# A change to a kernel

A Trainium2 kernel in raw Bass. Each change is traced through the code before it is run; then its result is given, and at the end why.

## The inputs

From the reference program:

~~~python
D_MODEL = 1024
BATCH = 1
SEQ = 256
DEPTH = 1
SC_WIDTH = D_MODEL // 4
SC_GROUPS = 4
SC_KERNEL = 3
SB_HEAD_DIM = 64
SB_HEADS = (D_MODEL // 4) // SB_HEAD_DIM
SB_WIDTH = SB_HEADS * SB_HEAD_DIM
SB_BLOCK = 128
SSM_INNER = D_MODEL // 2
SSM_HEAD_DIM = 64
SSM_HEADS = SSM_INNER // SSM_HEAD_DIM
SSM_GROUPS = 2
SSM_STATE = 64
SSM_CONV = 4
SSM_CHUNK = 256
SSM_CONV_DIM = SSM_INNER + 2 * SSM_GROUPS * SSM_STATE
N_BRANCH = 3
FFN_HIDDEN = -(-8 * D_MODEL // (3 * 256)) * 256
NORM_EPS = 1e-6
N_MOD = 6
PROJ_SIZES = (SC_WIDTH, SC_WIDTH, SC_WIDTH,
              SB_WIDTH, SB_WIDTH, SB_WIDTH,
              SSM_INNER, SSM_CONV_DIM, SSM_HEADS,
              D_MODEL, D_MODEL, D_MODEL)
IN_PROJ = sum(PROJ_SIZES)
MIX_WIDTH = D_MODEL
ATTN_WIDTH = MIX_WIDTH // 2
POOL_WIDTH = MIX_WIDTH - ATTN_WIDTH
N_HEADS = 8
HEAD_DIM = ATTN_WIDTH // N_HEADS
DILATED_BRANCHES = ((128, 1), (512, 4), (2048, 16))
MAX_SPAN = 2048
Q_BLOCK = 128
POOL_WINDOWS = (2, 4, 8, 16)
def setup_inputs(seed=0):
    out = dict(first_inputs(seed))
    for name, value in second_inputs(seed + 1).items():
        if name != "x":
            out[name + "_2"] = value
    return out
def setup_inputs(seed=0):
    import zlib
    import numpy as np
    out = dict(_drawn_inputs(seed))
    spreads = {}
    factors = {'ssm_conv_b': 8.0,
     'ssm_d': 6.394,
     'ssm_norm_w': 4.662,
     'b_ada_2': 5.412,
     'norm1_g_2': 5.341,
     'pool_scale_2': 3.599,
     'norm2_g_2': 3.697}
    for name, (base, spread) in spreads.items():
        noise = np.random.default_rng([zlib.crc32(name.encode()), seed]).standard_normal(out[name].shape)
        drawn = base * np.exp(spread * noise) if base else spread * noise
        out[name] = __import__('jax').numpy.asarray(drawn.astype(out[name].dtype))
    for name, factor in factors.items():
        out[name] = (out[name] * factor).astype(out[name].dtype)
    return out
~~~

## The kernel

This version passes the check below. Parts that the changes do not touch are left out, as marked.

~~~python
from contextlib import ExitStack
import numpy as np
import concourse.bass as bass
from concourse import mybir
ALU = mybir.AluOpType
ACT = mybir.ActivationFunctionType
F32 = mybir.dt.float32
F32R = mybir.dt.float32r
U32 = mybir.dt.uint32
X = mybir.AxisListType.X
P = 128
D = 1024
T = 256
# ... lines 14 to 17 left out
FB = 22
# ... lines 19 to 26 left out
ORDER = [("xbc", j) for j in range(3)] + [("sc", j) for j in range(3)] + [("qk", 0), ("qk", 1), ("v", 0)]
# ... lines 28 to 35 left out
AT = {name: n for n, name in enumerate(ORDER)}
# ... lines 37 to 46 left out
SMALL = {}
# ... lines 48 to 54 left out
    SMALL[_name] = (_at, _at + _n)
    _at += _n
SMALL_N = _at
def build(nc, stream, mod_w, small, x, band, final_g, expert_u, expert_v, out):
    with ExitStack() as ctx:
# ... lines 60 to 63 left out
        def sem(name):
            return ctx.enter_context(nc.semaphore(name))
# ... lines 66 to 68 left out
        def cut(t, at, *dims):
            n = int(np.prod(dims))
            v = t[:, at:at + n]
            if len(dims) == 2:
                return v.rearrange("p (a b) -> p a b", a=dims[0])
            if len(dims) == 3:
                return v.rearrange("p (a b c) -> p a b c", a=dims[0], b=dims[1])
            return v
# ... lines 77 to 80 left out
        areaA = sb("areaA", 8216)
        areaB = sb("areaB", 9728)
        sm = sb("small", SMALL_N)
# ... lines 84 to 92 left out
        modT = sb("modT", 96)
        cols = sb("cols", 64)
        stat = sb("stat", 64)
        dtb = sb("dtb", 192)
        ps = ctx.enter_context(nc.psum_tensor("ps", [P, 8, 512], F32))
        BM, BX = 2, 7
        B3 = 3
        def c_(name, a=0, b=None):
            lo, hi = SMALL[name]
            return sm[:, lo + a:(hi if b is None else lo + b)]
# ... lines 103 to 117 left out
        xbc = cut(areaA, 1554, 6, T)
# ... lines 119 to 126 left out
        decay = cut(areaB, 3072, 8, 384)
        a_rep = cut(areaB, 6144, 16, P)
        x_tok = cut(areaB, 8192, NT, 512)
        yb = cut(areaB, 9216, 2, T)
        yc = cut(areaB, 0, 4, T)
        ysq = cut(areaB, 1536, 4, T)
# ... lines 133 to 153 left out
        y_acc = [cut(areaA, 4096, D), cut(areaA, 5120, D)]
        y_alt = [cut(areaA, 6144, D), cut(areaA, 7168, D)]
# ... lines 156 to 161 left out
        tr = [cut(mT_flat, 256, NT * TOPK).bitcast(U32), cut(mT_flat, 416, NT * TOPK).bitcast(U32)]
        pos_f = [cut(mT_flat, 288, NT * TOPK), cut(mT_flat, 320, NT * TOPK)]
        pick = [cut(mT_flat, 352, NT * TOPK), cut(mT_flat, 384, NT * TOPK)]
        idx = sb("idx", NT * SLOTS, U32)
        idx_now = sb("idx_now", ROWS, U32)
# ... lines 167 to 173 stand in the diff
        c_silu = sem("c_silu")
        sq_sum, mean_sq, root = sem("sq_sum"), sem("mean_sq"), sem("root")
        xn_ready, x_T, col_ready, hT_act, hT_dve = (sem("xn_ready"), sem("x_T"), sem("col_ready"), sem("hT_act"),
                                                    sem("hT_dve"))
        evac = sem("evac")
        diag_ready, row_mm, row_ready = sem("diag_ready"), sem("row_mm"), sem("row_ready")
# ... lines 180 to 182 left out
        sb_z, sb_log, sb_lk, sb_sum, sb_arg, sb_att, sb_out, sb_y = (
            sem("sb_z"), sem("sb_log"), sem("sb_lk"), sem("sb_sum"), sem("sb_arg"), sem("sb_att"), sem("sb_out"),
            sem("sb_y"))
        acs_mm, dec_arg, dec_exp, xs_T, x_tok_ready, bc_mm, w_ready, y_mm = (
            sem("acs_mm"), sem("dec_arg"), sem("dec_exp"), sem("xs_T"), sem("x_tok_ready"), sem("bc_mm"),
            sem("w_ready"), sem("y_mm"))
        ysq_ready, ysum_mm, yms, yroot, yc_ready, ya_ready = (
            sem("ysq_ready"), sem("ysum_mm"), sem("yms"), sem("yroot"), sem("yc_ready"), sem("ya_ready"))
        merged = sem("merged")
        res_done = sem("res_done")
# ... lines 193 to 217 left out
        class Steps:
            def __init__(self, eng, s):
                self.eng, self.s, self.n = eng, s, 0
            def __call__(self, ins):
                ins.then_inc(self.s, 1)
                self.n += 1
            def wait(self, back=0):
                self.eng.wait_ge(self.s, self.n - back)
# ... lines 226 to 233 stand in the diff
            def load(i, s, split):
                if split:
                    sp.wait_ge(lo_dve, RING * i + (s - RING + 1 - SPLIT0))
                    sp.wait_ge(lo_pool, RING * i + (s - RING + 1 - SPLIT0))
                else:
                    sp.wait_ge(unit_done, RING * i + (s - RING + 1))
                sp.dma_start(slot[s], stream[bass.ds(RING * i + s, 1)].rearrange("o p n -> p (o n)"))\
                    .then_inc(w_in[s], 16)
            edge, edge2 = (SPLIT0 + RING) // RING, (SPLIT0 + SPLITS + RING) // RING
            with sp.Fori(1, edge) as i:
# ... lines 244 to 254 left out
            for t in range(NT):
                sp.wait_ge(out_ready, t + 1)
                sp.dma_start(out[t * P:(t + 1) * P, :], xn[:, t, :]).then_inc(out_done, 16)
            sp.wait_ge(out_done, 16 * NT)
        @block.tensor
        def _(pe):
            mm = nc.tensor.matmul
# ... lines 262 to 271 left out
            def mod_units(*ms):
                for m in ms:
                    pe.wait_ge(mod_summed, m + 1)
                    if m in MOD_READS:
                        pe.wait_ge(mod_read, MOD_READS.index(m) + 1)
                    mod_sum_over_partitions(m)
# ... lines 278 to 302 left out
            def bank_free():
                n = evacs[0]
                evacs[0] += 1
                if n >= 2:
                    pe.wait_ge(evac, n - 1)
                return n % 2
            def proj_T(kind, j):
                w = arrived(kind, j)
                gemm_T(w, bank_free(), hT).then_inc(unit_done, 1)
# ... lines 312 to 326 left out
            def broadcast_row(n):
                for h in range(2):
                    pe.wait_ge(diag_ready, n + 1)
                    if 2 * n + h > 0:
                        pe.wait_ge(row_ready, 2 * n + h)
                    mm(ps[:, BX, :], c_("ones"), diag[:, 512 * h:512 * h + 512], start=True, stop=True)\
                        .then_inc(row_mm, 1)
            def wide(kind, j, lhs, n_from_0=None):
                w = arrived(kind, j)
                bank = B3 + 2 * (j // 2)
                for t in range(NT):
                    for k in range(4):
                        kk = 4 * (j % 2) + k
                        last = mm(ps[:, bank + t, :], lhs[:, kk, t * P:(t + 1) * P], w[:, 512 * k:512 * k + 512],
# ... lines 341 to 348 stand in the diff
            for t in range(NT):
                for k in range(KC):
                    last = mm(ps[:, BX, 8 * t:8 * t + 8], hT[:, k, t * P:(t + 1) * P],
                              c_("w_dt", 8 * k, 8 * k + 8), start=(k == 0), stop=(k == KC - 1))
            last.then_inc(dt_mm, 1)
# ... lines 354 to 363 left out
            last.then_inc(unit_done, 1)
            def sb_scores(h, part, stop):
                r = slice(64 * (h % 2), 64 * (h % 2) + 64)
                q, k = qk[r, h // 2, :], qk[r, 2 + h // 2, :]
                if part == 0:
                    return mm(ps[:, B3 + h, 0:T], k[:, 0:P], q[:, :], start=True, stop=stop)
                return mm(ps[:, B3 + h, T:T + P], k[:, P:T], q[:, P:T], start=True, stop=stop)
            mod_units(8, 9)
            pe.wait_ge(evac, 8)
            for h in range(4):
                sb_scores(h, 0, True)
                last = sb_scores(h, 1, True)
            last.then_inc(sb_z, 1)
            for j in range(2):
                proj_T("z", j)
# ... lines 379 to 387 stand in the diff
                        sb_scores(h, 0, False)
                        mm(ps[:, B3 + h, P:T], c_("ones"), sbl[:, h, T:T + P], start=False, stop=False)
                        mm(ps[:, B3 + h, 0:T], c_("suffix"), sbl[:, h, 0:T], start=False, stop=True)
                        sb_scores(h, 1, False)
                        last = mm(ps[:, B3 + h, T:T + P], c_("suffix"), sbl[:, h, T:T + P], start=False, stop=True)
                    last.then_inc(sb_sum, 1)
                if j == 4:
                    for t in range(NT):
# ... lines 396 to 398 left out
                        for b in range(4):
                            last = nc.tensor.transpose(ps[:, BX, b * P:(b + 1) * P], xbc[:, b, t * P:(t + 1) * P],
                                                       c_("ident"))
                        last.then_inc(xs_T, 1)
                if j == 5:
# ... lines 404 to 408 left out
                    mm(acs[:, 8:16], c_("tri"), dtb[:, 24:32], start=False, stop=True).then_inc(acs_col_mm, 1)
                if j == 6:
                    pe.wait_ge(acs_read, 1)
                    pe.wait_ge(sb_att, 1)
                    pe.wait_ge(evac, 9)
                    for h in range(4):
                        r = slice(64 * (h % 2), 64 * (h % 2) + 64)
                        o = ps[r, BX, (h // 2) * T:(h // 2) * T + T]
                        mm(o, v1[:, 0, 64 * h:64 * h + 64], sba[:, h, 0:T], start=True, stop=True)
                        last = mm(o[:, P:T], v1[:, 1, 64 * h:64 * h + 64], sba[:, h, T:T + P], start=False, stop=True,
                                  skip_group_check=True)
                    last.then_inc(sb_out, 1)
                    pe.wait_ge(a_ready, 2)
                    lo = SMALL["tri"][0]
                    for h in range(8):
                        o = ps[:, B3 + h // 2, (h % 2) * T:(h % 2) * T + T]
                        mm(o, a_rep[:, h, :], sm[:, lo:lo + T], start=True, stop=True)
# ... lines 426 to 455 stand in the diff
                if j >= 2:
                    pe.wait_ge(merged, j - 1)
                w = arrived("br", j)
                banks = (3, 4, 5) if j % 2 == 0 else (6, 7, 0)
                at = 0
                for n, (y, kc) in enumerate(((ya, 2), (yb, 2), (yc, 4))):
                    for b in range(2):
                        for k in range(kc):
                            last = mm(ps[:, banks[n], b * T:(b + 1) * T], w[:, at:at + P], y[:, k, :],
# ... lines 465 to 475 stand in the diff
                gemm3_T(parts("gu", j), bank).then_inc(unit_done, 1)
            def down(w, first, final):
                for f in range(2):
                    for t in range(NT):
                        for n in range(2):
                            cols_f = slice(f * D + 512 * n, f * D + 512 * n + 512)
                            last = mm3(ps[:, B3 + 2 * n + t, :],
                                       [v[:, f, t * P:(t + 1) * P] for v in (hid_h, hid_l)],
                                       [v[:, cols_f] for v in w], first and f == 0, final and f == 1,
                                       skip_group_check=True)
                last.then_inc(unit_done, 1)
# ... lines 487 to 495 left out
            with pe.Fori(2, PAIRS) as i:
# ... lines 497 to 503 left out
                gemm3_T(w, 0).then_inc(unit_done, 1)
# ... lines 505 to 510 left out
                gemm3_T(parts_of(2), 1).then_inc(unit_done, 1)
# ... lines 512 to 514 left out
            pe.wait_ge(res_done, 1)
# ... lines 516 to 519 left out
            for j in range(4):
                w = parts("qk2", j)
                if j >= 2:
                    pe.wait_ge(evac, 23 + j - 1)
                gemm3_T(w, j % 2).then_inc(unit_done, 1)
            for kind, bank in (("v2", B3), ("u2", B3 + 2)):
                for j in range(2):
# ... lines 527 to 532 left out
                    last.then_inc(unit_done, 1)
            def att_scores(b):
                pe.wait_ge(evac, 31)
# ... lines 536 to 555 left out
            def att_values(b):
# ... lines 557 to 559 left out
                else:
                    pe.wait_ge(row_ready, 6)
                for n in range(4):
# ... lines 563 to 566 left out
                    last = mm(o[:, P:T], v2[:, 1, 64 * h:64 * h + 64], pT[:, n, T:384], start=False, stop=True,
                              skip_group_check=True)
                last.then_inc(at_pv, 1)
            att_scores(0)
            pe.wait_ge(band_in, 16)
            for g in range(4):
                o = ps[:, g // 2, (g % 2) * T:(g % 2) * T + T]
                mm(o, u2[:, 0, g * P:(g + 1) * P], band_sb[:, 0, g, :], start=True, stop=True)
                last = mm(o[:, P:T], u2[:, 1, g * P:(g + 1) * P], band_sb[:, 1, g, P:T], start=False, stop=True,
                          skip_group_check=True)
            last.then_inc(pool_mm, 1)
            pe.wait_ge(res_done, 2)
# ... lines 579 to 597 left out
            def sub_scores(h):
                pe.wait_ge(evac, 31 + h + 1)
# ... lines 600 to 607 left out
            for h in range(HEADS):
                w = arrived("wq", h)
                if h >= 2:
                    pe.wait_ge(evac, 31 + h - 1)
                gemm_T(w, h % 2, hT).then_inc(unit_done, 1)
# ... lines 613 to 618 left out
        def _(act):
            step = Steps(act, act_step)
            A = nc.scalar.activation
            def squares(n, source, outs):
                for m, (s, o) in enumerate(zip(source, outs)):
                    A(o, s, ACT.Square, accum_out=stat[:, 8 * (n % 4) + m:8 * (n % 4) + m + 1]).then_inc(sq_sum, 1)
            sq_n = [0]
            def square_root(n, w):
                act.wait_ge(mean_sq, n + 1)
                A(stat[:, 32 + 2 * (n % 8):32 + 2 * (n % 8) + w], stat[:, 48 + 2 * (n % 8):48 + 2 * (n % 8) + w],
                  ACT.Sqrt).then_inc(root, 1)
            def hT_part(n):
                for k in (0, 1, 4, 5):
                    act.wait_ge(x_T, KC // 2 * n + k // 2 + 1)
                    src = ps[:, B3 + k // 2, (k % 2) * T:(k % 2) * T + T]
                    if n < 3:
                        act.wait_ge(col_ready, (1, 3, 4)[n])
                        scale, bias = (cols[:, c + k:c + k + 1] for c in (16 * n, 16 * n + 8))
                        A(hT[:, k, :], src, ACT.Identity, scale=scale, bias=bias).then_inc(hT_act, 1)
                        if n in (1, 2):
                            A(hT_h[:, k, :], src, ACT.Identity, scale=scale, bias=bias).then_inc(hTh_act, 1)
                    else:
                        A(hT[:, k, :], src, ACT.Identity).then_inc(hT_act, 1)
            def copy_out(kind, j, dst, func=ACT.Identity, scale=1.0, bank=0, w=512):
                act.wait_ge(unit_done, DONE(kind, j))
                src = ps[:, bank, :].rearrange("p (b t) -> p b t", b=2)
                A(dst, src, func, scale=scale).then_inc(evac, 1)
            def split_hi(u, i=0):
                act.wait_ge(w_in[u % RING], i * 16 + 16 * (u // RING + 1))
                if u >= SPLIT0 + RING:
                    act.wait_ge(unit_done, i * RING + (u - RING + 1))
                A(w_hi[u % RING], slot[u % RING], ACT.Identity).then_inc(hi_ready, 1)
            def row_copy(n, dst):
# ... lines 652 to 659 stand in the diff
            square_root(0, 2)
            hT_part(0)
            n = 0
            for j in range(3):
                copy_out("xbc", j, xbc_raw[:, 2 * j:2 * j + 2, 3:], bank=n % 2)
# ... lines 665 to 669 left out
            A(dtb[:, 64:80], dtb[:, 48:64], ACT.Exp, scale=-1.0).then_inc(dt_exp, 1)
            act.wait_ge(dt_one, 1)
            A(dtb[:, 96:112], dtb[:, 80:96], ACT.Ln).then_inc(dt_log, 1)
# ... lines 673 to 680 left out
            step.wait()
            step(A(sbl, sbl, ACT.Exp, scale=-1.0))
            step.wait()
            A(sbl, sbl, ACT.Ln, bias=1.0).then_inc(sb_log, 1)
            for b in range(6):
                act.wait_ge(conv_done, b + 1)
                A(xbc[:, b, :], xbc[:, b, :], ACT.Silu, bias=c_("ssm_b", b, b + 1)).then_inc(xbc_ready, 1)
            for j in range(2):
                copy_out("z", j, zg[:, 2 * j:2 * j + 2, :], func=ACT.Silu, bank=n % 2)
                n += 1
            for j in range(12):
                copy_out("gl", j, gates[:, 2 * j:2 * j + 2, :], func=ACT.Sigmoid, bank=n % 2)
                n += 1
                if j == 4:
                    act.wait_ge(sb_arg, 1)
                    A(sba, sba, ACT.Exp).then_inc(sb_att, 1)
# ... lines 697 to 713 stand in the diff
            act.wait_ge(unit_done, DONE("wo", 3))
            squares(1, [ps[:, B3 + b, :] for b in range(4)],
                    [xn[:, b % 2, 512 * (b // 2):512 * (b // 2) + 512] for b in range(4)])
            square_root(1, 2)
            act.wait_ge(res_done, 1)
# ... lines 719 to 722 left out
            for f in range(2):
                act.wait_ge(unit_done, DONE("gu", f))
                A(sg[:, f, :], ps[:, f, 0:T], ACT.Silu).then_inc(silu_done, 1)
                split_hi(SPLIT0 + 3 + f)
            with act.Fori(1, PAIRS) as i:
                for f in range(2):
                    act.wait_ge(unit_done, 3 * i + (AT["gu", 2 + f] - 3 + 1))
                    act.wait_ge(hid_ready, 2 * i + (f - 1))
                    A(sg[:, f, :], ps[:, f, 0:T], ACT.Silu).then_inc(silu_done, 1)
# ... lines 732 to 737 left out
            act.wait_ge(unit_done, DONE("dn", PAIRS - 1))
# ... lines 739 to 741 left out
            act.wait_ge(res_done, 2)
# ... lines 743 to 750 left out
            for kind, dst, bank in (("v2", v2, B3), ("u2", u2, B3 + 2)):
                act.wait_ge(unit_done, DONE(kind, 1))
                for t in range(NT):
                    A(dst[:, t, :], ps[:, bank + t, :], ACT.Identity).then_inc(evac, 1)
# ... lines 755 to 760 left out
            def pT_copy(b):
# ... lines 762 to 764 left out
                A(pT, flat_ps[:, 0:1536].rearrange("p (a b) -> p a b", a=4), ACT.Identity).then_inc(at_pT, 1)
# ... lines 766 to 771 left out
            A(pooled, flat_ps[:, 0:1024].rearrange("p (a b) -> p a b", a=4), ACT.Identity).then_inc(pool_ev, 1)
# ... lines 773 to 786 left out
            act.wait_ge(res_done, 3)
# ... lines 788 to 790 left out
            def gate_exp(h):
                act.wait_ge(top_v, h + 1)
                A(gate_h, gate_h, ACT.Exp).then_inc(top_exp, 1)
            def gelu(h):
                act.wait_ge(row_used, ROWS * (2 * NT * h + NT + 1))
                A(now, now, ACT.Gelu).then_inc(gelu_done, 1)
            for h in range(HEADS + 1):
                if h < HEADS:
                    act.wait_ge(unit_done, DONE("wq", h))
                    if h >= 2:
                        act.wait_ge(s_mm, h - 1)
                    A(qh[:, h % 2, :], ps[:, h % 2, :], ACT.Identity).then_inc(evac, 1)
                if h == 0:
                    row_copy(5, gate_row)
                else:
# ... lines 806 to 808 left out
                    A(score, ps[:, B3 + (h - 1) % 4, :], ACT.Identity).then_inc(s_ready, 1)
# ... lines 810 to 818 left out
            act.wait_ge(res_done, 4)
# ... lines 820 to 822 left out
        def _(pool):
# ... lines 824 to 851 left out
            split_lo(SPLIT0)
            split_lo(SPLIT0 + 1)
            hT_split(1)
            split_lo(SPLIT0 + 2)
            load_mod(26)
# ... lines 857 to 864 stand in the diff
                split_lo(SPLIT0 + 5 - 3, i)
                load_mod(28, i)
# ... lines 867 to 872 stand in the diff
            for u in range(AT["qk2", 2], SPLIT0 + SPLITS):
                split_lo(u)
            pool.wait_ge(row_mm, 12)
            pool.dma_start(final_row[:, :], final_g).then_inc(final_in, 16)
            with pool.Fori(0, HEADS) as i:
# ... lines 878 to 894 left out
        def _(dve):
            V = nc.vector
            step = Steps(dve, dve_step)
            def rstd(n, pieces):
# ... lines 899 to 901 left out
                if pieces == 2:
                    step(V.tensor_tensor(stat[:, 8 * (n % 4) + 4:8 * (n % 4) + 6], src,
                                         stat[:, 8 * (n % 4) + 2:8 * (n % 4) + 4], ALU.add))
                    step.wait()
# ... lines 906 to 911 left out
                step.wait()
# ... lines 913 to 916 left out
            def hT_part(n):
                if n < 3:
                    dve.wait_ge(col_ready, (1, 3, 4)[n])
                for k in (2, 3, 6, 7):
                    dve.wait_ge(x_T, KC // 2 * n + k // 2 + 1)
                    src = ps[:, B3 + k // 2, (k % 2) * T:(k % 2) * T + T]
                    if n < 3:
                        scale, bias = (cols[:, c + k:c + k + 1] for c in (16 * n, 16 * n + 8))
                        ins = V.tensor_scalar(hT[:, k, :], src, scale, bias, ALU.mult, ALU.add)
                        if n in (1, 2):
                            step(ins)
                            step(V.tensor_scalar(hT_h[:, k, :], src, scale, bias, ALU.mult, ALU.add))
                            step.wait()
# ... lines 930 to 954 left out
            def mod_units(m0, m1):
                for m in range(m0, m1, 2):
                    if m == 0:
                        dve.wait_ge(c_silu, 1)
                    else:
                        dve.wait_ge(mod_used, m)
                    for n in range(2):
                        dve.wait_ge(*mod_arrived(m + n))
                    vec = cols[:, 48 + 8 * (m // 24):56 + 8 * (m // 24)]
                    for ins in mod_products([mod_place(m), mod_place(m + 1)], vec, step.wait):
                        step(ins)
            def modulation(m0, m1):
                dve.wait_ge(mod_used, m1)
                V.tensor_tensor(modT[:, 2 * m0:2 * m1], ps[:, BM, 2 * m0:2 * m1], c_("mod_b", 2 * m0, 2 * m1),
                                ALU.add).then_inc(mod_read, 1)
                dve.wait_ge(mod_read, MOD_READS.index(m1) + 1)
            ident8 = c_("ident").unsqueeze(1).to_broadcast([P, 8, P])
            diag3 = diag[:, :].rearrange("p (k n) -> p k n", k=8)
            def spread(n, vec):
                if n:
                    dve.wait_ge(row_mm, 2 * n)
                V.tensor_tensor(diag3, ident8, vec.unsqueeze(2).to_broadcast([P, 8, P]), ALU.mult)\
                    .then_inc(diag_ready, 1)
            def residual(n, r, rows):
                dve.wait_ge(row_ready, rows)
                for b in range(4):
                    t, lo = b % 2, 512 * (b // 2)
                    src = ps[:, B3 + b, :]
                    if r is None:
                        step(V.tensor_tensor(xn[:, t, lo:lo + 512], src, gate_row[:, lo:lo + 512], ALU.mult))
                    else:
                        step(V.scalar_tensor_tensor(out=xn[:, t, lo:lo + 512], in0=src, scalar=r[:, t:t + 1],
                                                    in1=gate_row[:, lo:lo + 512], op0=ALU.mult, op1=ALU.mult))
                step.wait()
                for t in range(NT):
                    ins = V.tensor_tensor(x_sb[:, t, :], x_sb[:, t, :], xn[:, t, :], ALU.add)
                    if t == 0:
                        step(ins)
                step.wait()
# ... lines 994 to 1001 stand in the diff
            modulation(0, 8)
            step(V.scalar_tensor_tensor(out=cols[:, 0:8], in0=modT[:, 8:16], scalar=1.0, in1=c_("g_pre_mix"),
                                        op0=ALU.add, op1=ALU.mult))
            step.wait()
            V.tensor_copy(cols[:, 8:16], modT[:, 0:8]).then_inc(col_ready, 1)
            dve.wait_ge(col_ready, 1)
            hT_part(0)
            for k in range(4):
                for b in range(6):
                    w = c_("ssm_w", 4 * b + k, 4 * b + k + 1)
                    if k == 0:
                        if b % 2 == 0:
                            dve.wait_ge(evac, b // 2 + 1)
                        step(V.tensor_scalar(xbc[:, b, :], xbc_raw[:, b, 0:T], w, None, ALU.mult))
                    else:
                        step.wait(5)
# ... lines 1018 to 1023 left out
                if k == 2:
                    step.wait()
# ... lines 1026 to 1031 left out
            step.wait()
# ... lines 1033 to 1036 left out
            V.tensor_scalar(u, e, 1.0, None, ALU.add).then_inc(dt_one, 1)
# ... lines 1038 to 1041 left out
            step.wait()
# ... lines 1043 to 1047 left out
            step.wait()
            step(V.tensor_tensor(dt, lin, dtb[:, 160:176], ALU.add))
            step.wait()
# ... lines 1051 to 1057 left out
            dve.wait_ge(evac, 6)
            step(V.tensor_tensor(cx[:, :, 2:], sc[:, 2:4, :], sc[:, 4:6, :], ALU.mult))
            step.wait()
            for k in range(3):
                for b in range(2):
# ... lines 1063 to 1065 left out
                    else:
                        step.wait(1)
                        step(V.scalar_tensor_tensor(out=ya[:, b, :], in0=cx[:, b, k:k + T], scalar=w,
                                                    in1=ya[:, b, :], op0=ALU.mult, op1=ALU.add))
            step.wait()
# ... lines 1071 to 1077 left out
            step.wait()
            V.tensor_tensor(sbl, sbl, c_("sb_keep").unsqueeze(1).to_broadcast([P, 4, 384]), ALU.mult)\
                .then_inc(sb_lk, 1)
            mod_units(12, 14)
            dve.wait_ge(sb_sum, 1)
            V.tensor_tensor(sba, z4, c_("sb_bias").unsqueeze(1).to_broadcast([P, 4, 384]), ALU.add)\
                .then_inc(sb_arg, 1)
            dve.wait_ge(acs_col_mm, 1)
            V.tensor_copy(dtb[:, 176:192], ps[:, BX, 0:16]).then_inc(acs_read, 1)
            mod_units(14, 16)
            dve.wait_ge(acs_mm, 1)
            dve.wait_ge(acs_read, 1)
            for h in range(8):
                col = ps[:, B3 + h // 2, (h % 2) * T:(h % 2) * T + T]
                V.scalar_tensor_tensor(out=decay[:, h, 0:T], in0=col, scalar=dtb[:, 176 + h:177 + h],
                                       in1=c_("ssm_bias", 0, T), op0=ALU.subtract, op1=ALU.add).then_inc(dec_arg, 1)
# ... lines 1094 to 1124 stand in the diff
            dve.wait_ge(yroot, 1)
            step(V.reciprocal(ysq[:, 0:2, :], ysq[:, 0:2, :]))
            step.wait()
            for b in range(4):
                ins = V.scalar_tensor_tensor(out=yc[:, b, :], in0=yc[:, b, :], scalar=c_("ssm_norm", b, b + 1),
                                             in1=ysq[:, b // 2, :], op0=ALU.mult, op1=ALU.mult)
                if b < 3:
# ... lines 1132 to 1137 stand in the diff
                    dve.wait_ge(evac, 23)
                banks = (3, 4, 5) if j % 2 == 0 else (6, 7, 0)
                pr = prod[3 * (j % 2):3 * (j % 2) + 3]
                for n in range(3):
                    step(V.tensor_tensor(pr[n], ps[:, banks[n], :].rearrange("p (b t) -> p b t", b=2),
                                         gates[:, 8 * n + 2 * j:8 * n + 2 * j + 2, :], ALU.mult))
                step.wait()
                step(V.tensor_tensor(pr[0], pr[0], pr[1], ALU.add))
                step.wait()
                V.tensor_tensor(mT[:, 2 * j:2 * j + 2, :], pr[0], pr[2], ALU.add).then_inc(merged, 1)
            mod_units(20, 24)
# ... lines 1149 to 1151 left out
            dve.wait_ge(res_done, 1)
            normalise(1, rstd(2, 1))
            hT_part(1)
            def hidden(f, i=0):
                dve.wait_ge(silu_done, i * 2 + (f + 1))
                up = ps[:, f, T:2 * T]
                V.tensor_tensor(hid[:, f, :], sg[:, f, :], up, ALU.mult).then_inc(hid_step, 1)
                V.tensor_tensor(hid_h[:, f, :], sg[:, f, :], up, ALU.mult).then_inc(hid_step, 1)
                dve.wait_ge(hid_step, i * 4 + (2 * f + 2))
                V.tensor_tensor(hid_l[:, f, :], hid[:, f, :], hid_h[:, f, :].bitcast(F32), ALU.subtract)\
                    .then_inc(hid_ready, 1)
            split_lo(SPLIT0 + 2)
            hidden(0)
            mod_units(24, 26)
            hidden(1)
            split_lo(SPLIT0 + 3)
            split_lo(SPLIT0 + 4)
# ... lines 1169 to 1174 stand in the diff
                own = [0]
                for ins in mod_products([mod_place(26), mod_place(27)], cols[:, 56:64],
# ... lines 1177 to 1184 stand in the diff
            modulation(20, 48)
            step(V.tensor_tensor(modT[:, 40:48], modT[:, 40:48], c_("g_post_ffn"), ALU.mult))
            step(V.scalar_tensor_tensor(out=cols[:, 32:40], in0=modT[:, 56:64], scalar=1.0, in1=c_("norm1"),
                                        op0=ALU.add, op1=ALU.mult))
            step.wait()
            V.tensor_copy(cols[:, 40:48], modT[:, 48:56]).then_inc(col_ready, 1)
            spread(1, modT[:, 40:48])
            residual(1, rstd(3, 2), 4)
            dve.wait_ge(res_done, 2)
            normalise(2, rstd(4, 1))
            spread(2, modT[:, 64:72])
# ... lines 1196 to 1198 left out
            V.scalar_tensor_tensor(out=modT[:, 80:88], in0=modT[:, 80:88], scalar=1.0, in1=c_("norm2"),
                                   op0=ALU.add, op1=ALU.mult).then_inc(col_ready, 2)
            for b in range(2):
# ... lines 1202 to 1211 left out
                step.wait()
# ... lines 1213 to 1216 left out
                step.wait()
# ... lines 1218 to 1222 left out
                step.wait()
                for t, (lo, hi) in enumerate(((0, P), (P, 384))):
                    step(V.tensor_reduce(stat[:, 16 + 4 * t:20 + 4 * t], pnrm[:, :, lo:hi], X, ALU.add))
                step.wait()
                step(V.reciprocal(stat[:, 16:24], stat[:, 16:24]))
                step.wait()
# ... lines 1229 to 1234 left out
                step.wait()
                ins.then_inc(at_p, 1)
            dve.wait_ge(col_ready, 6)
            spread(3, modT[:, 80:88])
            spread(4, modT[:, 72:80])
            dve.wait_ge(unit_done, DONE("wo2", 3))
            residual(2, None, 6)
            dve.wait_ge(res_done, 3)
            spread(5, modT[:, 88:96])
            r = rstd(5, 1)
            dve.wait_ge(row_ready, 10)
# ... lines 1246 to 1248 left out
            step.wait()
            for t in range(NT):
                V.tensor_tensor(xn[:, t, :], xn[:, t, :], shift_row[:, :], ALU.add).then_inc(xn_ready, 1)
# ... lines 1252 to 1292 left out
            def route_pairs(h):
# ... lines 1294 to 1315 left out
                V.scalar_tensor_tensor(out=idx[:, bass.ds(NT * TOPK * h, NT * TOPK)], in0=pick[0], scalar=float(P),
                                       in1=pick[1], op0=ALU.mult, op1=ALU.add).then_inc(idx_ready, 1)
# ... lines 1318 to 1329 left out
            def weights(h):
                z = stat[:, 0:NT]
                dve.wait_ge(top_exp, h + 1)
                V.tensor_reduce(z, gate_h, X, ALU.add).then_inc(weigh_step, 1)
# ... lines 1334 to 1342 left out
            def weighted_sums(h, next_head=None):
                for t in range(NT):
                    if t and next_head is not None:
                        route_pairs(next_head)
                    for r in range(ROWS):
# ... lines 1348 to 1350 left out
                        V.scalar_tensor_tensor(out=y, in0=row[r], scalar=weight[:, t, r:r + 1], in1=y,
                                               op0=ALU.mult, op1=ALU.add).then_inc(row_used, 1)
# ... lines 1353 to 1355 left out
            step.wait()
# ... lines 1357 to 1369 left out
            dve.wait_ge(row_ready, 12)
            for t in range(NT):
                step(V.tensor_tensor(y_acc[t], y_acc[t], y_alt[t], ALU.add))
            step.wait()
            for t in range(NT):
                step(V.tensor_tensor(y_acc[t], y_acc[t], gate_row[:, :], ALU.mult))
            step.wait()
# ... lines 1377 to 1380 left out
            step.wait()
            ins.then_inc(res_done, 1)
            r = rstd(6, 1)
            dve.wait_ge(final_in, 16)
            dve.wait_ge(res_done, 4)
# ... lines 1386 to 1401 left out
def _constants():
# ... lines 1403 to 1410 left out
    band = np.zeros((P, NT, 4, T))
# ... lines 1412 to 1422 left out
def kernel(**inputs):
# ... lines 1424 to 1435 left out
    hidden = FB * P
# ... lines 1437 to 1451 left out
    consts, band = _constants()
# ... lines 1453 to 1468 left out
    small = np.concatenate([np.asarray(pieces[n], dtype=np.float32) for n in SMALL], 1)
# ... lines 1470 to 1483 left out
~~~

## The check

Each version is built for the chip and then run in the instruction-level simulator with its race detector on. The run must end, and the outputs must be finite and agree with the reference within bounds. A version can fail by a data race, a semaphore race, a deadlock, NaN or inf, wrong values, a read of memory that it has not written, or a refusal by the build. The simulator fills memory that was never written with NaN and refuses most reads of bytes that still belong to an earlier tile.

## Change 1, to the kernel above

~~~diff
--- before.py
+++ after.py
@@ -167,7 +167,7 @@
         gate_h = sb("gate_h", NT * ROWS)[:, :].rearrange("p (t r) -> p t r", t=NT)
         now = sb("now", NT * ROWS)[:, :].rearrange("p (t r) -> p t r", t=NT)
         weight = sb("weight", NT * ROWS)[:, :].rearrange("p (t r) -> p t r", t=NT)
-        small_in, x_in, band_in, final_in = sem("small_in"), sem("x_in"), sem("band_in"), sem("final_in")
+        c_in, small_in, x_in, band_in, final_in = sem("c_in"), sem("small_in"), sem("x_in"), sem("band_in"), sem("final_in")
         w_in = [sem(f"w_in{s}") for s in range(RING)]
         unit_done = sem("unit_done")
         dve_step, act_step = sem("dve_step"), sem("act_step")
@@ -226,8 +226,10 @@
         block = ctx.enter_context(nc.Block())
         @block.sync
         def _(sp):
-            sp.dma_start(sm[:, :], small).then_inc(small_in, 16)
+            n_c = SMALL["c2"][1]
+            sp.dma_start(sm[:, 0:n_c], small[:, 0:n_c]).then_inc(c_in, 16)
             sp.dma_start(x_sb, x).then_inc(x_in, 16)
+            sp.dma_start(sm[:, n_c:], small[:, n_c:]).then_inc(small_in, 16)
             sp.wait_ge(mod_summed, MOD_EARLY - 1)
             for s in range(RING):
                 sp.dma_start(slot[s], stream[s]).then_inc(w_in[s], 16)
@@ -341,8 +343,9 @@
                                   start=(kk == 0), stop=(kk == KC - 1))
                 last.then_inc(unit_done, 1)
             pe.wait_ge(small_in, 16)
-            mod_units(*range(8))
+            mod_units(0, 1)
             transposes(0)
+            mod_units(*range(2, 8))
             hT_wait(0)
             for j in range(3):
                 proj_T("xbc", j)
@@ -379,9 +382,8 @@
             mod_units(10, 11)
             for j in range(12):
                 proj_T("gl", j)
-                if j in (3, 7, 8, 9):
-                    m = 12 + 2 * (3, 7, 8, 9).index(j)
-                    mod_units(m, m + 1)
+                if j == 3:
+                    mod_units(12, 13)
                 if j == 2:
                     pe.wait_ge(sb_lk, 1)
                     for h in range(4):
@@ -426,30 +428,36 @@
                         last = mm(o[:, P:T], a_rep[:, 8 + h, :], c_("tri"), start=False, stop=True,
                                   skip_group_check=True)
                     last.then_inc(acs_mm, 1)
-            pe.wait_ge(evac, 23)
-            for g in range(2):
-                r = slice(64 * g, 64 * g + 64)
-                mm(ps[:, g, 0:T], xbc[r, 4, 0:P], xbc[r, 5, :], start=True, stop=True)
-                last = mm(ps[:, g, T:T + P], xbc[r, 4, P:T], xbc[r, 5, P:T], start=True, stop=True)
-            last.then_inc(bc_mm, 1)
-            pe.wait_ge(sb_y, 1)
+                    mod_units(14, 15)
+                if j == 7:
+                    pe.wait_ge(dec_arg, 16)
+                    for g in range(2):
+                        r = slice(64 * g, 64 * g + 64)
+                        mm(ps[:, B3 + g, 0:T], xbc[r, 4, 0:P], xbc[r, 5, :], start=True, stop=True)
+                        last = mm(ps[:, B3 + g, T:T + P], xbc[r, 4, P:T], xbc[r, 5, P:T], start=True, stop=True)
+                    last.then_inc(bc_mm, 1)
+                if j == 8:
+                    pe.wait_ge(w_ready, 16)
+                    for h in range(8):
+                        r = slice(64 * (h % 2), 64 * (h % 2) + 64)
+                        b = h // 2
+                        o = ps[r, B3 + 2 + b // 2, (b % 2) * T:(b % 2) * T + T]
+                        mm(o, x_tok[:, 0, 64 * h:64 * h + 64], decay[:, h, 0:T], start=True, stop=True)
+                        last = mm(o[:, P:T], x_tok[:, 1, 64 * h:64 * h + 64], decay[:, h, T:T + P], start=False, stop=True,
+                                  skip_group_check=True)
+                    last.then_inc(y_mm, 1)
+                    mod_units(16, 17)
+                if j == 9:
+                    pe.wait_ge(ysq_ready, 1)
+                    pe.wait_ge(sb_y, 1)
+                    for g in range(2):
+                        for b in range(2):
+                            last = mm(ps[:, BX, g * T:(g + 1) * T], c_("ones"), ysq[:, 2 * g + b, :], start=(b == 0),
+                                      stop=(b == 1))
+                    last.then_inc(ysum_mm, 1)
+                    mod_units(18, 19)
+            pe.wait_ge(yms, 1)
             broadcast_row(0)
-            pe.wait_ge(w_ready, 16)
-            for h in range(8):
-                r = slice(64 * (h % 2), 64 * (h % 2) + 64)
-                b = h // 2
-                o = ps[r, B3 + b // 2, (b % 2) * T:(b % 2) * T + T]
-                mm(o, x_tok[:, 0, 64 * h:64 * h + 64], decay[:, h, 0:T], start=True, stop=True)
-                last = mm(o[:, P:T], x_tok[:, 1, 64 * h:64 * h + 64], decay[:, h, T:T + P], start=False, stop=True,
-                          skip_group_check=True)
-            last.then_inc(y_mm, 1)
-            pe.wait_ge(ysq_ready, 1)
-            pe.wait_ge(row_ready, 2)
-            for g in range(2):
-                for b in range(2):
-                    last = mm(ps[:, BX, g * T:(g + 1) * T], c_("ones"), ysq[:, 2 * g + b, :], start=(b == 0),
-                              stop=(b == 1))
-            last.then_inc(ysum_mm, 1)
             pe.wait_ge(ya_ready, 1)
             pe.wait_ge(yc_ready, 1)
             for j in range(4):
@@ -465,11 +473,11 @@
                                       start=(k == 0), stop=(k == kc - 1))
                             at += P
                 last.then_inc(unit_done, 1)
-            mod_units(20, 21)
             pe.wait_ge(merged, 4)
             for j in range(4):
                 wide("wo", j, mT)
-            mod_units(22, 23)
+                if j in (0, 2):
+                    mod_units(20 + j, 21 + j)
             transposes(1)
             hT_wait(1)
             def gate_up(j, bank):
@@ -652,8 +660,9 @@
                 for h in range(2):
                     act.wait_ge(row_mm, 2 * n + h + 1)
                     A(dst[:, 512 * h:512 * h + 512], ps[:, BX, :], ACT.Identity).then_inc(row_ready, 1)
+            act.wait_ge(c_in, 16)
+            A(cols[:, 48:64], c_("c", 0, 16), ACT.Silu).then_inc(c_silu, 1)
             act.wait_ge(small_in, 16)
-            A(cols[:, 48:64], c_("c", 0, 16), ACT.Silu).then_inc(c_silu, 1)
             A(dtb[:, 32:40], c_("a_log"), ACT.Exp).then_inc(a_exp, 1)
             act.wait_ge(x_in, 16)
             squares(0, [x_sb[:, t, :] for t in range(NT)], [xn[:, t, :] for t in range(NT)])
@@ -697,17 +706,18 @@
                     for t in range(NT):
                         act.wait_ge(xs_T, t + 1)
                         A(x_tok[:, t, :], ps[:, BX, :], ACT.Identity).then_inc(x_tok_ready, 1)
-                if j == 8:
+                if j == 6:
                     act.wait_ge(sb_out, 1)
                     A(yb, ps[:, BX, :].rearrange("p (b t) -> p b t", b=2), ACT.Identity).then_inc(sb_y, 1)
-                if j == 10:
+                if j == 6:
                     for hh in range(2):
                         act.wait_ge(dec_arg, 8 * hh + 8)
                         A(decay[:, 4 * hh:4 * hh + 4, :], decay[:, 4 * hh:4 * hh + 4, :], ACT.Exp)\
                             .then_inc(dec_exp, 1)
+                if j == 9:
+                    act.wait_ge(yms, 1)
+                    A(ysq[:, 0:2, :], ysq[:, 0:2, :], ACT.Sqrt).then_inc(yroot, 1)
             row_copy(0, gate_row)
-            act.wait_ge(yms, 1)
-            A(ysq[:, 0:2, :], ysq[:, 0:2, :], ACT.Sqrt).then_inc(yroot, 1)
             act.wait_ge(merged, 4)
             split_hi(SPLIT0)
             split_hi(SPLIT0 + 1)
@@ -857,8 +867,6 @@
             load_mod(27)
             split_lo(SPLIT0 + 3)
             split_lo(SPLIT0 + 4)
-            pool.wait_ge(res_done, 1)
-            pool.dma_start(cut(areaA, 4096, 2048), band).then_inc(band_in, 16)
             load_mod(28)
             load_mod(29)
             with pool.Fori(1, PAIRS - 1) as i:
@@ -867,6 +875,7 @@
                 load_mod(29, i)
                 split_lo(SPLIT0 + 6 - 3, i)
                 split_lo(SPLIT0 + 7 - 3, i)
+            pool.dma_start(cut(areaA, 4096, 2048), band).then_inc(band_in, 16)
             for u in range(AT["dn", PAIRS - 1], AT["qk2", 2]):
                 split_lo(u)
             hT_split(2)
@@ -994,8 +1003,6 @@
                 ins.then_inc(res_done, 1)
             step(V.memset(xbc_raw[:, :, 0:3], 0.0))
             step(V.memset(cx[:, :, 0:2], 0.0))
-            dve.wait_ge(x_in, 16)
-            dve.wait_ge(small_in, 16)
             mod_units(0, 2)
             normalise(0, rstd(0, 1))
             mod_units(2, 8)
@@ -1094,31 +1101,25 @@
                 V.scalar_tensor_tensor(out=decay[:, h, T:384], in0=col[:, P:T], scalar=dtb[:, 184 + h:185 + h],
                                        in1=c_("ssm_bias", T, 384), op0=ALU.subtract, op1=ALU.add)\
                     .then_inc(dec_arg, 1)
-            mod_units(16, 20)
-            modulation(8, 20)
-            step(V.tensor_tensor(modT[:, 16:24], modT[:, 16:24], c_("g_post_mix"), ALU.mult))
-            step.wait()
-            spread(0, modT[:, 16:24])
-            step(V.scalar_tensor_tensor(out=cols[:, 16:24], in0=modT[:, 32:40], scalar=1.0, in1=c_("g_pre_ffn"),
-                                        op0=ALU.add, op1=ALU.mult))
-            V.tensor_copy(cols[:, 24:32], modT[:, 24:32]).then_inc(col_ready, 2)
             dve.wait_ge(bc_mm, 1)
             for h in range(8):
                 if h % 4 == 0:
                     dve.wait_ge(dec_exp, h // 4 + 1)
                 for t, (lo, hi) in enumerate(((0, T), (T, 384))):
                     V.scalar_tensor_tensor(out=decay[:, h, lo:hi], in0=decay[:, h, lo:hi],
-                                           scalar=dt[:, 8 * t + h:8 * t + h + 1], in1=ps[:, h // 4, lo:hi],
+                                           scalar=dt[:, 8 * t + h:8 * t + h + 1], in1=ps[:, B3 + h // 4, lo:hi],
                                            op0=ALU.mult, op1=ALU.mult).then_inc(w_ready, 1)
+            mod_units(16, 18)
             dve.wait_ge(y_mm, 1)
             for b in range(4):
                 step(V.scalar_tensor_tensor(out=yc[:, b, :], in0=xbc[:, b, :], scalar=c_("ssm_d", b, b + 1),
-                                            in1=ps[:, B3 + b // 2, (b % 2) * T:(b % 2) * T + T],
+                                            in1=ps[:, B3 + 2 + b // 2, (b % 2) * T:(b % 2) * T + T],
                                             op0=ALU.mult, op1=ALU.add))
             step.wait()
             step(V.tensor_tensor(yc, yc, zg, ALU.mult))
             step.wait()
             V.tensor_tensor(ysq, yc, yc, ALU.mult).then_inc(ysq_ready, 1)
+            mod_units(18, 20)
             dve.wait_ge(ysum_mm, 1)
             V.tensor_scalar(ysq[:, 0:2, :], ps[:, BX, :].rearrange("p (b t) -> p b t", b=2), 1.0 / (2 * P), EPS, ALU.mult,
                             ALU.add).then_inc(yms, 1)
@@ -1132,6 +1133,13 @@
                     step(ins)
             step.wait()
             ins.then_inc(yc_ready, 1)
+            modulation(8, 20)
+            step(V.tensor_tensor(modT[:, 16:24], modT[:, 16:24], c_("g_post_mix"), ALU.mult))
+            step.wait()
+            spread(0, modT[:, 16:24])
+            step(V.scalar_tensor_tensor(out=cols[:, 16:24], in0=modT[:, 32:40], scalar=1.0, in1=c_("g_pre_ffn"),
+                                        op0=ALU.add, op1=ALU.mult))
+            V.tensor_copy(cols[:, 24:32], modT[:, 24:32]).then_inc(col_ready, 2)
             for j in range(4):
                 dve.wait_ge(unit_done, DONE("br", j))
                 if j == 0:
@@ -1169,6 +1177,8 @@
             mod_units(26, 28)
             with dve.Fori(1, PAIRS) as i:
                 split_lo(SPLIT0 + 5 - 3, i)
+                dve.wait_ge(unit_done, 3 * i + (AT["dn", 0] - 3 + 1))
+                hidden(0, i)
                 dve.wait_ge(mod_used, 2 * i + 26)
                 for n in range(2):
                     dve.wait_ge(mod_in[n], 16 * i + (mod_arrived(26)[1]))
@@ -1177,8 +1187,6 @@
                                         lambda n: dve.wait_ge(mod_step, 14 * i + (own[0] - n - 14))):
                     ins.then_inc(mod_step, 1)
                     own[0] += 1
-                dve.wait_ge(unit_done, 3 * i + (AT["dn", 0] - 3 + 1))
-                hidden(0, i)
                 hidden(1, i)
                 split_lo(SPLIT0 + 6 - 3, i)
                 split_lo(SPLIT0 + 7 - 3, i)
~~~

### Trace

1. Hunks in order.
 - A new semaphore `c_in`.
 - sp splits the `sm` load at `SMALL["c2"][1]`; `x` goes between the parts.
 - PE runs mod units 0,1, then `transposes(0)`, then 2..7.
 - PE `gl` loop: units 14,15 move to j=6, `bc` to j=7 (banks 3,4), `y_mm` to j=8 (banks 5,6) with units 16,17, `ysum` to j=9 (bank 7) with 18,19. `wait_ge(evac, 23)` and `wait_ge(row_ready, 2)` go; a `yms` wait stands before `broadcast_row(0)`.
 - Units 20..23 move inside the `wo` loop.
 - ACT waits `c_in` before the Silu; `sb_y` and `dec_exp` move to j=6, `yroot` to j=9.
 - Pool's `band` DMA moves behind its loop and loses `res_done`.
 - DVE loses its `x_in` and `small_in` waits; units 16..19 are spread out; `modulation(8, 20)` and `spread(0)` come after `yc_ready`; DVE indexes match the new banks; `hidden(0, i)` moves ahead of the mod products.

2. Start-up: who orders the bytes of `sm` and `x_sb`? The Silu reads `c_("c", 0, 16)` after `c_in` 16. That `c` and `c2` head the table rests on lines 48 to 54, left out. DVE's unit 0 waits `c_silu`. `rstd(0, 1)` depends on ACT's square and root, and ACT passed `small_in` and `x_in` before them; so `x_sb` is ordered as far as the printed lines show. `c_("mod_b")` is read after `mod_used` 8, and PE passed `small_in` before its first unit.

3. Early deadlock? DVE makes units 0,1, normalises, then for m=2 waits `mod_used` 2. PE supplies that from `mod_units(0, 1)` before `transposes(0)`, whose xn comes from the normalise. ACT's root needs neither. No cycle.

4. j=6. PE waits `acs_read`, `sb_att`, `evac` 9, emits `sb_out` and `acs_mm`, then sums units 14,15. DVE produces 14,15 after `acs_read` and before its `acs_mm` wait, and their `mod_used` 14 came at j=3. ACT at j=6 evacuates first, then waits `sb_out`, then `dec_arg` 8 and 16; DVE reaches those after `acs_mm`. PE's gl 8 needs ACT's evacuation of gl 6, issued before those waits. The chain runs forward.

5. j=7. `pe.wait_ge(dec_arg, 16)` means all 16 reads of banks 3..6 have finished, so banks 3,4 are free. Is `xbc` block 5 written? The six `xbc` Silu instructions precede the z and gl evacuations on ACT. PE's `bank_free` at gl 7 has waited for the evacuation of gl 5, and ScalarE is strict FIFO, so the blocks are there.

6. j=8. `w_ready` 16 needs `bc_mm` and `dec_exp` 2, both earlier. Output is bank 5 for b=0,1 and bank 6 for b=2,3, whose acs data DVE has read. Each group closes before the next `start=True` in the same quadrants, so cleared bits harm nothing. DVE's units 16,17 come before its `y_mm` wait; PE sums them after `y_mm`. Then DVE writes `yc` and `ysq` at areaB 0 and 1536. Whatever PE read there for `sb_out` was finished at j=6, since matmuls complete in order.

7. j=9. PE waits `ysq_ready` and `sb_y`, so ACT has emptied BX (bank 7), then `ysum`. DVE's units 18,20 need `mod_used` 18, supplied at j=8 after `y_mm`; DVE then takes `ysum_mm`, gives `yms`; ACT at j=9 takes `yms`, gives `yroot`. PE's gl 11 needs gl 9's evacuation, issued before that wait. No cycle, and yc_ready follows.

8. After the loop: `pe.wait_ge(yms, 1)`, so BX has been read. `broadcast_row(0)`: h=0 waits `diag_ready` 1, writes BX, `row_mm` 1. h=1 waits `row_ready` 1, writes BX again, `row_mm` 2. ACT's `row_copy(0, gate_row)` then reads `ps[:, BX, :]` a second time and increments `row_ready` to 2.

9. Question: what replaces the removed `evac` 23 wait? Bank 0 is written by `br` j=1. `row_ready` 1 comes from an ACT instruction queued behind gl 11's evacuation, and that queue is FIFO, so reaching 1 implies both last evacuations. Bank 0 is covered.

10. Question: what replaces `pe.wait_ge(row_ready, 2)`? After `row_mm` 2, PE waits `ya_ready` and `yc_ready`. Both come from DVE: `yc_ready` is issued before `spread(0)`, hence before `row_mm` even reaches 1. Neither says anything about ACT's second copy.

11. Next the `br` loop. j=0: `banks` (3,4,5), no `merged` wait. j=1: `banks` is (6, 7, 0), and `if j >= 2` still skips `merged`. With n=1 the matmul writes `ps[:, 7, b * T:(b + 1) * T]`, start=True. BX is 7. So PE overwrites bank 7 while ACT's h=1 read of BX is held back by nothing PE has seen. The last `row_ready` value PE waited for is 1.

12. Could `arrived("br", 1)` close it? Its body is left out, but the weights' semaphore is `w_in`, and sp's loads wait `unit_done`, or `lo_dve` and `lo_pool` in split units; the printed load carries no `row_ready`. The sixteen matmuls of j=0 give time, not order. In the old text the `row_ready` 2 wait stood before `ysum`, and `yc_ready` in turn followed `yms`; both steps closed bank 7. The Trainium skill's PSUM page says the hardware does not arbitrate two engines on one bank and quadrant, and asks for semaphore guards by bank. This pair is unordered.

13. The rest. Units 20,21 after wo 0 and 22,23 after wo 2: DVE makes 20..23 after the merges, with `mod_used` 22 given after wo 0; bank 2 is apart from wo's 3..6. m=20 is expected to wait `mod_read` 2, which `modulation(8, 20)` gives earlier. `hidden(0, i)` first only reorders DVE work; its `silu_done` and `unit_done` come from ACT and PE, with no visible need of unit 26. The band DMA now depends on Pool's loop having passed `res_done` 1 indirectly through `split_lo`; those lines are left out, so this stays open but likely.

14. Weighing: no deadlock or misread value found on the way. The first fault is the unordered pair in bank 7: ACT's second `row_copy(0)` read against PE's `br` j=1 write, present in the dependency order whatever the timing. The race detector should report it; values would probably come out right otherwise.

Verdict before the run: it fails with a data race (chance of passing: 10 in 100).

### Result

The version failed with a data race.

~~~text
PsumBankConflict: PSUM bank conflict (core 0): PE WRITE(ps) and the earlier Activation READ(ps) both use PSUM bank 7, partitions 0-31, and nothing orders them: the earlier instruction is Activation instruction #52 and engine PE is only synchronized with Activation instructions through #51.
Prior Instruction I-2199 : ACT Activation wait:S[row_mm]>=2 out=[dt.float32@gate_row_set+512:[[1024, 128], [1, 512]]] in=[dt.float32@ps_set+3584:[[4096, 128], [1, 512]], 0, 1, 0] func=ActivationFunctionType.Identity  update:S[row_ready]++1
Current Instruction I-836 :  PE Matmult out=[dt.float32@ps_set+3584:[[4096, 128], [1, 256]]] in=[dt.float32@areaB_set+9216:[[9728, 128], [1, 256]], dt.float32@ring_set+512:[[6144, 128], [1, 128]]] start_tensor_calc=True stop_tensor_calc=False tile_size=(128, 128) tile_position=(0, 0) 
~~~

## Trying a fix

Step 11 found it. The PE write I-836 is the first bank-7 matmul of `br` j=1 (areaB 9216 is `yb`). Activation #52, I-2199, is ACT's second `row_copy(0, gate_row)` read, while PE knows only #51. PE must wait `row_ready` 2 before that write.

~~~diff
--- before.py
+++ after.py
@@ -464,4 +464,6 @@
                 if j >= 2:
                     pe.wait_ge(merged, j - 1)
+                elif j == 1:
+                    pe.wait_ge(row_ready, 2)
                 w = arrived("br", j)
                 banks = (3, 4, 5) if j % 2 == 0 else (6, 7, 0)
~~~

`row_ready` 2 follows ACT's second read, so bank 7 is free before `br` j=1, and j=0 stays unguarded in banks 3 to 5. ACT needs only `row_mm` 2, already issued, so no cycle arises. The count stays 2 until the next broadcast. What remains is a later fault hidden by this stop: the moved band DMA or `hidden(0, i)`, both resting partly on left-out lines. A pass is likely. Chance of passing: 82 in 100.

The patched version passed the check.

The patched version passed, so the bank 7 conflict is gone and no later fault stopped the check; it was not run on a chip. The patch cures the fault and keeps every line of the change. The new wait stands ahead of all of `br` j=1, so it also holds back the four matmuls into bank 6, which the conflict does not touch. It adds nothing to j=0, whose banks 3 to 5 are covered by PE's earlier waits on `w_ready` and `ysq_ready`. The forecast's doubts about the band DMA and `hidden(0, i)` rested on left-out lines; no run tested either hunk alone.

## Why change 1 failed

The Trainium skill's PSUM page decides it: two engines on one bank and quadrant are not arbitrated, so a semaphore has to part them. Before the change, `pe.wait_ge(row_ready, 2)` ahead of `ysum` put ACT's second `row_copy(0, gate_row)` read before every later PE write to bank 7. On a chip an overlap would raise `PSUM_COLLISION` and spoil data; the sixteen matmuls of j=0 and the four into bank 6 that PE issues before this write order nothing (not run).

The trace in hindsight. The trace's verdict was right. Steps 10 and 11 decided it: `yc_ready` says nothing of ACT's second copy, and j=1 writes bank 7.

Step 7 is false in "DVE's units 18,20": `mod_units(18, 20)` makes units 18 and 19.

Step 2 rested on left-out lines for the place of `c` and `c2`; step 12 partly on the unseen body of `arrived`, and the message confirms that no order came from it. Step 13 left the `band` move open; the patched version keeps that move and the rearranged `gl` loop, and the check found no fault in the whole. The closing remark of step 14 on values was a guess that no run shows.

To carry over. When a removed wait parted two engines on a PSUM bank, find the next access to that bank and quadrant by any other engine, here a write in the second trip of a later loop. Check that some wait, direct or through a chain of waits, orders it after the last earlier access and not only after the one before that.
